# A change to a kernel

A Trainium2 kernel in raw Bass. Each change is traced through the code before it is run; then its result is given, and at the end why.

## The inputs

From the reference program:

~~~python
D_MODEL = 1024
BATCH = 1
SEQ = 512
DEPTH = 1
MEM_TOKENS = 256
D_FF = 2816
NORM_EPS = 1e-6
GDN_HEADS = 4
GDN_HEAD_DIM = 128
GDN_WIDTH = GDN_HEADS * GDN_HEAD_DIM
GDN_CONV = 4
GDN_CHUNK = 64
MOBA_HEADS = 4
MOBA_HEAD_DIM = 64
MOBA_WIDTH = MOBA_HEADS * MOBA_HEAD_DIM
MOBA_BLOCK = 256
MOBA_TOPK = 3
MOBA_Q_BLOCK = 128
MEM_HEADS = 4
MEM_HEAD_DIM = 64
MEM_WIDTH = MEM_HEADS * MEM_HEAD_DIM
D_MIX = GDN_WIDTH + MOBA_WIDTH + MEM_WIDTH
IN_SPLITS = (GDN_WIDTH, GDN_WIDTH, GDN_WIDTH, GDN_WIDTH, GDN_HEADS, GDN_HEADS,
             MOBA_WIDTH, MOBA_WIDTH, MOBA_WIDTH, MEM_WIDTH)
kernel_name = "hymba_gdn_moba_macaron_layer"
_drawn_inputs = setup_inputs
def setup_inputs(seed: int = 0) -> dict:
    key = jax.random.key(seed)
    ks = jax.random.split(key, 24)
    f32 = jnp.float32
    L = DEPTH
    d_in = sum(IN_SPLITS)
    def dense(k, fan_in, fan_out):
        return jax.random.normal(k, (L, fan_in, fan_out), f32) * fan_in ** -0.5
    def gain(k, n):
        return 1.0 + 0.02 * jax.random.normal(k, (L, n), f32)
    dt = jnp.exp(jax.random.uniform(ks[8], (L, GDN_HEADS), f32, math.log(1e-3), math.log(1e-1)))
    return {
        "x": jax.random.normal(ks[0], (BATCH, SEQ, D_MODEL), f32),
        "mem": jax.random.normal(ks[1], (BATCH, MEM_TOKENS, D_MODEL), f32),
        "ffn1_norm": gain(ks[2], D_MODEL),
        "ffn1_w_gate": dense(ks[3], D_MODEL, D_FF),
        "ffn1_w_up": dense(ks[4], D_MODEL, D_FF),
        "ffn1_w_down": dense(ks[5], D_FF, D_MODEL),
        "mix_norm": gain(ks[6], D_MODEL),
        "w_in": dense(ks[7], D_MODEL, d_in),
        "gdn_conv_w": jax.random.normal(ks[9], (L, GDN_CONV, 3 * GDN_WIDTH), f32) * GDN_CONV ** -0.5,
        "gdn_a_log": jnp.log(jax.random.uniform(ks[10], (L, GDN_HEADS), f32, 1.0, 16.0)),
        "gdn_dt_bias": dt + jnp.log(-jnp.expm1(-dt)),
        "gdn_out_norm": gain(ks[11], GDN_HEAD_DIM),
        "moba_q_norm": gain(ks[12], MOBA_HEAD_DIM),
        "moba_k_norm": gain(ks[13], MOBA_HEAD_DIM),
        "mem_norm": gain(ks[14], D_MODEL),
        "w_mem_kv": dense(ks[15], D_MODEL, 2 * MEM_WIDTH),
        "mem_q_norm": gain(ks[16], MEM_HEAD_DIM),
        "mem_k_norm": gain(ks[17], MEM_HEAD_DIM),
        "w_out": dense(ks[18], D_MIX, D_MODEL),
        "ffn2_norm": gain(ks[19], D_MODEL),
        "ffn2_w_gate": dense(ks[20], D_MODEL, D_FF),
        "ffn2_w_up": dense(ks[21], D_MODEL, D_FF),
        "ffn2_w_down": dense(ks[22], D_FF, D_MODEL),
    }
def setup_inputs(seed=0):
    import zlib
    import numpy as np
    out = dict(_drawn_inputs(seed))
    spreads = {}
    factors = {'ffn1_norm': 5.773,
     'mix_norm': 4.022,
     'gdn_out_norm': 20.352,
     'moba_q_norm': 196.241,
     'moba_k_norm': 144.86,
     'mem_norm': 32.981,
     'mem_q_norm': 27.458,
     'mem_k_norm': 33.616,
     'ffn2_norm': 34.517}
    for name, (base, spread) in spreads.items():
        noise = np.random.default_rng([zlib.crc32(name.encode()), seed]).standard_normal(out[name].shape)
        drawn = base * np.exp(spread * noise) if base else spread * noise
        out[name] = __import__('jax').numpy.asarray(drawn.astype(out[name].dtype))
    for name, factor in factors.items():
        out[name] = (out[name] * factor).astype(out[name].dtype)
    return out
~~~

## The kernel

This version passes the check below. Parts that the changes do not touch are left out, as marked.

~~~python
from contextlib import ExitStack
import concourse.bass as bass
from concourse import mybir
F32 = mybir.dt.float32
F32R = mybir.dt.float32r
ALU = mybir.AluOpType
ACT = mybir.ActivationFunctionType
AX = mybir.AxisListType
P = 128
T = 512
NC_ = T // P
D = 1024
KD = D // P
M = 256
MC = M // P
FG = 2816 // 256
H = 4
DH = 64
EPS = 1e-6
SCALE = DH ** -0.5
LEVELS = 7
SLOPES = [2.0 ** (-8.0 * (h + 1) / H) for h in range(H)]
U_FFN = [2, 2 + 3 * FG + 12 + 4]
U_FIRST, U_MEM = 0, 2
PIECES = [0, 2, 4, 6, 8]
NP = len(PIECES) - 1
U_IN = 2 + 3 * FG
U_OUT = U_IN + 12
UNITS = U_FFN[1] + 3 * FG
RAW = 2
RING = 3
EARLY = 4
C_ID, C_UP, C_ONE, C_NEG, C_LEV = 0, P, 2 * P, 3 * P, 4 * P
C_IDC = C_LEV + (LEVELS - 1) * DH
C_REL = C_IDC + DH
C_SEL = C_REL + T
C_N = C_SEL + 2
S_G1, S_GM, S_G2, S_GMEM = 0, KD, 2 * KD, 3 * KD
S_CONV = 4 * KD
S_OG = S_CONV + 12 * 4
S_MQ, S_MK, S_CQ, S_CK = S_OG + 1, S_OG + 2, S_OG + 3, S_OG + 4
S_ALOG = S_OG + 5
S_DT = S_ALOG + H
S_N = S_DT + H
def build(nc, stream, x_in, mem_in, ab_in, small_in, const_in, out):
    with ExitStack() as ctx:
        arena_bytes = 208 * 1024
        arena = ctx.enter_context(nc.sbuf_tensor("arena", [P, (arena_bytes - 600) // 4], F32))
        base = (nc.sbuf_base - arena_bytes + 600 + 255) // 256 * 256
        cursor = [base]
        def place(name, shape, dt=F32, at=None):
            size = 4
            for n in shape[1:]:
                size *= n
            if at is None:
                at = cursor[0]
                cursor[0] += (size + 31) // 32 * 32
            return nc.alloc_sbuf_tensor_at(name, shape, dt, offset=at), at, at + (size + 31) // 32 * 32
        def sem(name):
            return ctx.enter_context(nc.semaphore(name))
# ... lines 61 to 98 left out
        pt, pt_at, _ = place("pt", [P, NC_, H, P])
        xt, xt_at, _ = place("xt", [P, NC_, H, P])
        dec, dec_at, _ = place("dec", [P, H, P])
        at_, _, _ = place("at", [P, 2, H, P])
# ... lines 103 to 108 left out
        two = 2 * T * 4
        one = T * 4
# ... lines 111 to 143 left out
        psum = [ctx.enter_context(nc.psum_tensor(f"bank{i}", [P, T], F32)) for i in range(8)]
# ... lines 145 to 147 left out
        def level(l):
            return cst[:, C_LEV + l * DH:C_LEV + (l + 1) * DH]
        def over_heads(ap):
            return ap.unsqueeze(1).broadcast_to([P, H, DH])
        def heads(bank):
            return psum[bank][:, :].rearrange("p (h t) -> p h t", h=H)
        def blocks(bank):
            return psum[bank][:, 0:H * DH].rearrange("p (h t) -> p h t", h=H)
        half = (slice(0, DH), slice(DH, P))
        def turned(q, r):
            return slice(P * q + DH * r, P * q + DH * r + DH)
        def product(q, r):
            return slice(M + P * r + DH * q, M + P * r + DH * q + DH)
        S_AT = M + P
        def step(bank):
            return psum[bank][:, S_AT:S_AT + P].rearrange("p (q t) -> p q t", q=2)
        def col(c):
            return small[:, c:c + 1]
        (G_A, G_B, G_NEG, G_EXP, G_LN, G_G, G_EB, G_BETA, G_GC, G_GL, G_GT, G_EG, G_EGL, G_ET,
         G_RKB, G_SR) = range(16)
        G_GK = G_LN
        G_IRK, G_LB = G_NEG, G_EXP
        def gate(n, m=1):
            return gates[:, n:n + m, :]
        def gate_hc(n):
            return gates[:, n, :].rearrange("p (h c) -> p h c", h=H)
        def gcol(n, h, c):
            return gates[:, n, h * NC_ + c:h * NC_ + c + 1]
        cst_in, masks_in, small_sem, ab_sem, out_done = (
            sem(n) for n in ("cst_in", "masks_in", "small_sem", "ab_sem", "out_done"))
        mem_sems = [sem(f"mem_in{i}") for i in range(2)]
        w0_in = [sem(f"w0_in{i}") for i in range(NP - 1)]
        half_in = [sem(f"half_in{i}") for i in range(3)]
        warm_ready = sem("warm_ready")
        piece_hi, piece_lo = sem("piece_hi"), sem("piece_lo")
        gain_ready, cv_raw = sem("gain_ready"), sem("cv_raw")
        x_sem = [sem(f"x_in{i}") for i in range(NP)]
        raw_in = [sem(f"raw_in{i}") for i in range(RAW)]
        w_hi, w_lo, w_used = sem("w_hi"), sem("w_lo"), sem("w_used")
        cv_ready = sem("cv_ready")
        dve_chain = sem("dve_chain")
        ab_hi, ab_lo = sem("ab_hi"), sem("ab_lo")
        mem_hi, mem_lo, mem_sq, mem_sum, mem_stat = (
            sem(n) for n in ("mem_hi", "mem_lo", "mem_sq", "mem_sum", "mem_stat"))
        ck_ps, cv_ps, rm_ready = (sem(n) for n in ("ck_ps", "cv_ps", "rm_ready"))
        ck_raw, ck_sq, rmk_ready, ckbc_ps, ck_ready = (
            sem(n) for n in ("ck_raw", "ck_sq", "rmk_ready", "ckbc_ps", "ck_ready"))
        mean_ready, root_ready = sem("mean_ready"), sem("root_ready")
        a_hi, a_lo, sq_ready, stat_done = sem("a_hi"), sem("a_lo"), sem("sq_ready"), sem("stat_done")
        rtm_ready, rbc_ps, r_ready = sem("rtm_ready"), sem("rbc_ps"), sem("r_ready")
        gate_done, gate_scaled, silu_done, up_done = (
            sem(n) for n in ("gate_done", "gate_scaled", "silu_done", "up_done"))
        silu_scaled, h_done, h_hi, h_lo = sem("silu_scaled"), sem("h_done"), sem("h_hi"), sem("h_lo")
        down_done, x_added = sem("down_done"), sem("x_added")
        p_done, p_evac, conv_done, qkv_ready = sem("p_done"), sem("p_evac"), sem("conv_done"), sem("qkv_ready")
        sqk_ready, sqk_used, z_ready = sem("sqk_ready"), sem("sqk_used"), sem("z_ready")
        sqa_ready, sqa_used = sem("sqa_ready"), sem("sqa_used")
        ab_ps, ab_sb, ab_tm = sem("ab_ps"), sem("ab_sb"), sem("ab_tm")
        g_dve, g_act, g_pe = sem("g_dve"), sem("g_act"), sem("g_pe")
        gates_ready, rqk_ready, ratt_ready = sem("gates_ready"), sem("rqk_ready"), sem("ratt_ready")
        prep_ps = [sem(f"prep_ps{i}") for i in range(5)]
        dpre, dexp, eg_ready = sem("dpre"), sem("dexp"), sem("eg_ready")
        kt_ready, bv_ready, qe_ready, at_ready, pt_ready = (
            sem(n) for n in ("kt_ready", "bv_ready", "qe_ready", "at_ready", "pt_ready"))
        mkbc_ps, mk_ready = sem("mkbc_ps"), sem("mk_ready")
        b_ready, bt_ps, xt_ps, xt_sb, y_ps, y_sb, xyx_ps, x_upd = (
            sem(n) for n in ("b_ready", "bt_ps", "xt_ps", "xt_sb", "y_ps", "y_sb", "xyx_ps", "x_upd"))
        sum_ready = sem("sum_ready")
        s_ps, nm_ready, exp_done, pr_ready, pt_ps, pt_sb, pv_done, yb_hi, yb_lo = (
            sem(n) for n in ("s_ps", "nm_ready", "exp_done", "pr_ready", "pt_ps", "pt_sb", "pv_done",
                             "yb_hi", "yb_lo"))
        ks_ps, r_sb, v_ps, v_sb, o_ps, o_sb, kv_ps, s_upd = (
            sem(n) for n in ("ks_ps", "r_sb", "v_ps", "v_sb", "o_ps", "o_sb", "kv_ps", "s_upd"))
        o_stat, ro_ready, obc_ps, y_tm, y_hi, y_lo = (
            sem(n) for n in ("o_stat", "ro_ready", "obc_ps", "y_tm", "y_hi", "y_lo"))
        wo_ps, xo_added = sem("wo_ps"), sem("xo_added")
        def wslice(parts, u, k, c0, n, width):
            s = u % RING
            return parts[:, s, k * width + c0:k * width + c0 + n]
        LAST = LEVELS - 1
        def n_x(pair, l, j):
            return 4 * (LEVELS * pair + l) + 2 * j
        def n_b(pair, l, j):
            return 2 * (LAST * pair + l) + j
        def n_t(pair, l, j):
            return 2 * (LEVELS * pair + l - 1) + j
        def n_last(pair, j):
            return 2 * (LEVELS * pair + LAST - 1) + 2 * j + 2
        def n_y(pair, l, j):
            return 2 * (LAST * pair + l - 1) + j
        STAT_BANKS = [(6, 7), (4, 5), (4, 5)]
        PREP_BANKS = [(3, 4, 5, 6), (3, 4, 5, 6), (7, 2, 1, 0), (7, 4, 5, 6)]
        MK_BANKS = (3, 6)
        INV_BANKS = [((3, 4), (5, 6)), ((4, 5), (6, 7))]
        def in_bank(q):
            return q % 4 if q < 16 else (q - 16) % 3
        A_PREP, A_LEVEL0, A_LEVEL, A_SCAN = 0, 4, 5, 19
        jobs = [(kind, h, c) for c in range(NC_) for kind in ("moba", "mem") for h in range(H)]
        NJ = len(jobs)
        JC = 2 * H
        block = ctx.enter_context(nc.Block())
        @block.sync
        def _(sp):
            def part(u, c0, c1, done):
                sp.dma_start(raw[:, u % RAW, c0:c1], stream[u:u + 1, :, c0:c1].rearrange("o p n -> (o p) n")
                             ).then_inc(done, 16)
            sp.dma_start(small[:], small_in).then_inc(small_sem, 16)
            for i in range(NP):
                k0, k1 = PIECES[i], PIECES[i + 1]
                part(0, 256 * k0, 256 * k1, w0_in[i] if i < NP - 1 else raw_in[0])
                sp.dma_start(x[:, k0:k1, :], x_in[:, k0:k1, :]).then_inc(x_sem[i], 16)
# ... lines 259 to 272 left out
            with sp.Fori(2, UNITS // RAW) as i:
                for s in range(RAW):
                    sp.wait_ge(w_lo, RAW * i + (s + 1 - RAW))
                    sp.dma_start(raw[:, s, :], stream[bass.ds(i * RAW + s, 1), :, :].rearrange("o p n -> (o p) n")
                                 ).then_inc(raw_in[s], 16)
            for d in range(KD):
                sp.wait_ge(x_added, 2 * KD * FG - KD + d + 1)
                sp.dma_start(out[:, d, :], x[:, d, :]).then_inc(out_done, 16)
            sp.wait_ge(out_done, 16 * KD)
        @block.gpsimd
        def _(pool):
            period = RAW * RING
            MIX = U_IN // period * period + period
            MIX_END = (U_OUT + 2) // period * period + period
            def split(u, count):
                pool.wait_ge(w_hi, count + 1)
                nc.gpsimd.tensor_tensor(wlo[:, u % RING, :], raw[:, u % RAW, :],
                                        whi[:, u % RING, :].bitcast(F32), ALU.subtract).then_inc(w_lo, 1)
            nc.gpsimd.memset(warm[:].bitcast(F32), 0.0).then_inc(warm_ready, 1)
            pool.wait_ge(w_lo, EARLY)
            for s in range(EARLY, period):
                split(s, s)
            with pool.Fori(1, MIX // period) as i:
                for s in range(period):
                    split(s, i * period + s)
            def masks(pair, l):
                for j in range(2):
                    if l == 0:
                        pool.wait_ge(at_ready, 2 * (2 * pair + j + 1))
                        if pair == 1:
                            pool.wait_ge(w_used, U_OUT)
                    elif l == 1:
                        pool.wait_ge(bt_ps, 2 * pair + j + 1)
                    else:
                        pool.wait_ge(y_ps, n_y(pair, l - 1, j) + 1)
                    nc.gpsimd.tensor_tensor(bm[pair][:, j, :, :], at_[:, j, :, 0:DH], over_heads(level(l)),
                                            ALU.mult).then_inc(b_ready, 1)
            pool.wait_ge(masks_in, 16)
            for u in range(MIX, U_IN + 12):
                if u == U_IN + 2:
                    pool.wait_ge(sum_ready, 2)
                split(u, u)
            for l in range(LAST):
                masks(0, l)
                if l in (3, 5):
                    u = U_OUT + (l - 3) // 2
                    split(u, u)
            for l in range(LAST):
                masks(1, l)
            for u in range(U_OUT + 2, MIX_END):
                split(u, u)
            with pool.Fori(MIX_END // period, UNITS // period) as i:
                for s in range(period):
                    split(s, i * period + s)
        @block.scalar
        def _(act):
            A = nc.scalar
            def weight_hi(u, count=None, loads=None):
                count = u if count is None else count
                loads = u // RAW if loads is None else loads
                act.wait_ge(raw_in[u % RAW], loads * 16 + 16)
                if not (isinstance(count, int) and count < RING):
                    act.wait_ge(w_used, count + (1 - RING))
                A.activation(whi[:, u % RING, :], raw[:, u % RAW, :], ACT.Copy).then_inc(w_hi, 1)
            def sqrt(n, width):
                act.wait_ge(mean_ready, n + 1)
                A.activation(root[:, 0:width], msq_[:, 0:width], ACT.Sqrt).then_inc(root_ready, 1)
            def x_parts(stage, gain, ready, unit=None):
                for d in range(KD):
                    if d == 3 and unit is not None:
                        weight_hi(unit)
                    ready(d)
                    x_high(stage, gain, d)
                    x_square(stage, d)
            def part_hi(u, c0, c1, landed, count, done):
                act.wait_ge(landed, count)
                A.activation(whi[:, u % RING, c0:c1], raw[:, u % RAW, c0:c1], ACT.Copy).then_inc(done, 1)
            def x_high(stage, gain, d):
                A.activation(x_hi[stage][:, d, :], x[:, d, :], ACT.Copy, scale=col(gain + d)).then_inc(a_hi, 1)
            def x_square(stage, d):
                A.activation(x_sq[stage][:, d, :], x[:, d, :], ACT.Square).then_inc(sq_ready, 1)
            for i in range(NP):
                k0, k1 = PIECES[i], PIECES[i + 1]
                if i < NP - 1:
                    part_hi(0, 256 * k0, 256 * k1, w0_in[i], 16, piece_hi)
                else:
                    part_hi(0, 256 * k0, 256 * k1, raw_in[0], 16, w_hi)
                if i == 0:
                    act.wait_ge(small_sem, 16)
                act.wait_ge(x_sem[i], 16)
# ... lines 363 to 388 left out
            def ffn_last(f, units):
                n0, u0 = 2 * FG * f, U_FFN[f]
                i = FG - 1
                for a in range(2):
                    act.wait_ge(gate_scaled, 2 * i + (n0 + a + 1))
                    A.activation(gbuf[:, a, :], gbuf[:, a, :], ACT.Silu).then_inc(silu_done, 1)
                act.wait_ge(w_used, 3 * i + (u0 - 1))
                for a in range(2):
                    act.wait_ge(h_done, 2 * i + (n0 + a + 1))
                    A.activation(hhi[:, a, :], gbuf[:, a, :], ACT.Copy).then_inc(h_hi, 1)
                for u in units:
                    weight_hi(u)
# ... lines 401 to 406 left out
                    def hi(m):
                        v = u0 + 3 * b + m
                        weight_hi(v, 6 * j + v, 3 * j + v // RAW)
# ... lines 410 to 420 left out
            for n in range(9):
# ... lines 422 to 433 left out
                for q in (2 * n, 2 * n + 1):
                    if q < 12:
                        act.wait_ge(conv_done, q + 1)
                        A.activation(qkv[:, q, :], cout[:, q % 2, :], ACT.Silu).then_inc(qkv_ready, 1)
                        if q < 8:
                            if q >= 4:
                                act.wait_ge(sqk_used, q - 3)
                            act.wait_ge(qkv_ready, q + 1)
                            A.activation(sqk[:, q % 4, :], qkv[:, q, :], ACT.Square).then_inc(sqk_ready, 1)
# ... lines 443 to 458 left out
            def prep_decay(c):
                g = PREP_BANKS[c][0]
                act.wait_ge(dpre, c + 1)
                A.activation(dec[:], dec[:], ACT.Exp).then_inc(dexp, 1)
                A.activation(heads(g), heads(g), ACT.Exp).then_inc(eg_ready, 1)
            def prep_keys(c):
                act.wait_ge(prep_ps[3], c + 1)
                for h in range(H):
                    A.activation(kt[:, c, h, :], heads(PREP_BANKS[c][1])[:, h, :], ACT.Copy,
                                 scale=gcol(G_ET, h, c)).then_inc(kt_ready, 1)
                act.wait_ge(prep_ps[4], c + 1)
                for h in range(H):
                    A.activation(qkv[:, 8 + h, c * P:(c + 1) * P], heads(PREP_BANKS[c][2])[:, h, :],
                                 ACT.Copy, scale=gcol(G_IRK, h, c)).then_inc(bv_ready, 1)
            def level_copy(pair, l, j):
                t, y = INV_BANKS[pair][j]
                if l < LAST:
                    act.wait_ge(y_ps, n_y(pair, l, j) + 1)
                    A.activation(ty[pair][:, j, 0:M + P], psum[t][:, 0:M + P], ACT.Copy).then_inc(xt_sb, 1)
                    A.activation(ty[pair][:, j, M + P:T], psum[y][:, M:M + P], ACT.Copy).then_inc(y_sb, 1)
                else:
                    act.wait_ge(xt_ps, 2 * pair + j + 1)
                    for r in reversed(half):
                        A.activation(xt[r, 2 * pair + j, :, r], blocks(t)[r, :, :], ACT.Copy).then_inc(xt_sb, 1)
                    act.wait_ge(y_ps, n_y(pair, l, j) + 1)
                    A.activation(ty[pair][half[1], j, 0:M], psum[y][half[1], 0:M], ACT.Copy).then_inc(y_sb, 1)
            def weights_out(a):
                kind, h, c = jobs[a]
# ... lines 487 to 497 left out
            def attention(s):
                if 2 <= s < NJ + 2:
                    kind, h, c = jobs[s - 2]
                    n = c + 1 if kind == "moba" else MC
                    act.wait_ge(pt_ps, s - 1)
                    A.activation(ptr[(s - 2) % 3][:, 0:n, :], heads(2)[:, 0:n, :], ACT.Copy).then_inc(pt_sb, 1)
                if s < NJ:
                    weights_out(s)
                if s >= JC + 2 and (s - 2) % JC == 0:
                    c = (s - 2) // JC - 1
                    act.wait_ge(pv_done, JC // 2 * (c + 1))
                    A.activation(ahi[:, 4:8, c * P:(c + 1) * P], heads(3), ACT.Copy).then_inc(yb_hi, 1)
# ... lines 510 to 571 left out
        def _(dve):
            V = nc.vector
            links = [0]
            def link(ins):
                links[0] += 1
                ins.then_inc(dve_chain, 1)
                dve.wait_ge(dve_chain, links[0])
            def mean(n, src, dst, scale):
                V.tensor_scalar(dst, src, scale, EPS, ALU.mult, ALU.add).then_inc(mean_ready, 1)
                dve.wait_ge(mean_ready, n + 1)
            def rsqrt(n, width, dst, done):
                m, y, t, i0 = msq_[:, 0:width], root[:, 0:width], newt[:, 0:width], inv0[:, 0:width]
                dve.wait_ge(root_ready, n + 1)
                link(V.reciprocal(i0, y))
                link(V.scalar_tensor_tensor(out=t, in0=m, scalar=-0.5, in1=i0, op0=ALU.mult, op1=ALU.mult))
                link(V.tensor_tensor(t, t, i0, ALU.mult))
                V.scalar_tensor_tensor(out=dst, in0=t, scalar=1.5, in1=i0, op0=ALU.add,
                                       op1=ALU.mult).then_inc(done, 1)
            def x_low(stage, gain, d):
                dve.wait_ge(a_hi, KD * stage + d + 1)
                V.scalar_tensor_tensor(out=x_lo[stage][:, d, :], in0=x[:, d, :], scalar=col(gain + d),
                                       in1=x_hi[stage][:, d, :].bitcast(F32), op0=ALU.mult,
                                       op1=ALU.subtract).then_inc(a_lo, 1)
            def sum_tiles(sq, done):
                link(V.tensor_tensor(sq[:, 0:4, :], sq[:, 0:4, :], sq[:, 4:8, :], ALU.add))
                link(V.tensor_tensor(sq[:, 0:2, :], sq[:, 0:2, :], sq[:, 2:4, :], ALU.add))
                V.tensor_tensor(sq[:, 0, :], sq[:, 0, :], sq[:, 1, :], ALU.add).then_inc(done, 1)
# ... lines 599 to 617 left out
            def part_lo(u, c0, c1, split, count, done):
                dve.wait_ge(split, count)
                V.tensor_tensor(wlo[:, u % RING, c0:c1], raw[:, u % RAW, c0:c1],
                                whi[:, u % RING, c0:c1].bitcast(F32), ALU.subtract).then_inc(done, 1)
            def mem_low(k0, k1):
                for k in range(k0, k1):
                    dve.wait_ge(mem_hi, k + 1)
                    V.scalar_tensor_tensor(out=memlo[:, k, :], in0=memx[:, k, :], scalar=col(S_GMEM + k),
                                           in1=memhi[:, k, :].bitcast(F32), op0=ALU.mult,
                                           op1=ALU.subtract).then_inc(mem_lo, 1)
# ... lines 628 to 641 left out
            def mem_sums():
                dve.wait_ge(mem_sq, 1)
                link(V.tensor_tensor(memsq[:, 0:4, :], memsq[:, 0:4, :], memsq[:, 4:8, :], ALU.add))
                link(V.tensor_tensor(memsq[:, 0:2, :], memsq[:, 0:2, :], memsq[:, 2:4, :], ALU.add))
                V.tensor_tensor(msum[:, :], memsq[:, 0, :], memsq[:, 1, :], ALU.add).then_inc(mem_sum, 1)
# ... lines 647 to 667 left out
            def ck_finish():
                dve.wait_ge(ckbc_ps, 1)
                dve.wait_ge(ck_raw, 2)
                V.scalar_tensor_tensor(out=ck[:].rearrange("p j t -> p (j t)"), in0=psum[5][:],
                                       scalar=gain_qk[:, 1:2], in1=ck[:].rearrange("p j t -> p (j t)"),
                                       op0=ALU.mult, op1=ALU.mult).then_inc(ck_ready, 1)
# ... lines 674 to 687 left out
            def ffn_low(n_of, b):
                for a in range(2):
                    dve.wait_ge(h_hi, n_of(a) + 1)
                    V.tensor_tensor(hlo[:, 2 * b + a, :], gbuf[:, a, :], hhi[:, 2 * b + a, :].bitcast(F32),
                                    ALU.subtract).then_inc(h_lo, 1)
            def ffn_add(before, d):
                dve.wait_ge(down_done, before + (d + 1))
                V.scalar_tensor_tensor(out=x[:, d, :], in0=psum[4 + d % 4][:], scalar=0.5, in1=x[:, d, :],
                                       op0=ALU.mult, op1=ALU.add).then_inc(x_added, 1)
# ... lines 697 to 727 left out
            def evacuate(q, dst):
                dve.wait_ge(p_done, q + 1)
                V.tensor_tensor(dst, psum[in_bank(q)][:], rbc[:], ALU.mult).then_inc(p_evac, 1)
            def conv(q):
                o, i = cout[:, q % 2, :], cin[:, q % 2, :]
                dve.wait_ge(p_evac, q + 1)
                if q >= 2:
                    dve.wait_ge(qkv_ready, q - 1)
                w = S_CONV + 4 * q
                link(V.tensor_scalar(o, i[:, 0:T], col(w), None, ALU.mult))
                for j in (1, 2):
                    link(V.scalar_tensor_tensor(out=o, in0=i[:, j:j + T], scalar=col(w + j), in1=o,
                                                op0=ALU.mult, op1=ALU.add))
                V.scalar_tensor_tensor(out=o, in0=i[:, 3:3 + T], scalar=col(w + 3), in1=o,
                                       op0=ALU.mult, op1=ALU.add).then_inc(conv_done, 1)
# ... lines 743 to 750 left out
            V.tensor_copy(abt[:, :], psum[6][0:8, :]).then_inc(ab_sb, 1)
            dve.wait_ge(sqk_used, 8)
            mean(4, psum[7][:, 0:32], msq_[:, 0:32], 1.0)
            dve.wait_ge(conv_done, 12)
# ... lines 755 to 799 left out
            def mv_evacuate(c):
                dve.wait_ge(p_done, 18 + c + 1)
                V.tensor_scalar(mv[:, c, :], psum[in_bank(18 + c)][:, 0:M], rtm[:, 1, c:c + 1], None,
                                ALU.mult).then_inc(p_evac, 1)
            def prep_decay(c):
                dve.wait_ge(prep_ps[0], c + 1)
                if c >= 1:
                    dve.wait_ge(at_ready, 2 * c)
                    dve.wait_ge(pt_ready, c)
                for h in range(H):
                    i = V.scalar_tensor_tensor(out=dec[:, h, :], in0=heads(PREP_BANKS[c][0])[:, h, :],
                                               scalar=gcol(G_GK, h, c), in1=negmask, op0=ALU.subtract, op1=ALU.add)
                i.then_inc(dpre, 1)
            def prep(c):
                gb, _, kb, qb = PREP_BANKS[c]
                dve.wait_ge(dexp, c + 1)
                if c >= 2:
                    dve.wait_ge(b_ready, n_b(1, 0, 0))
                    dve.wait_ge(y_ps, n_y(0, LAST, c % 2) + 1)
                dve.wait_ge(prep_ps[1], c + 1)
                V.tensor_tensor(at_[half[0], c % 2, :, :], heads(kb)[half[0], :, :], dec[half[0], :, :],
                                ALU.mult).then_inc(at_ready, 1)
                V.tensor_tensor(at_[half[1], c % 2, :, 0:DH], heads(kb)[half[1], :, half[1]],
                                dec[half[1], :, half[1]], ALU.mult).then_inc(at_ready, 1)
                dve.wait_ge(prep_ps[2], c + 1)
                V.tensor_tensor(pt[:, c, :, :], heads(qb), dec[:], ALU.mult).then_inc(pt_ready, 1)
                dve.wait_ge(eg_ready, c + 1)
                V.tensor_tensor(qkv[:, 0:H, c * P:(c + 1) * P], qkv[:, 0:H, c * P:(c + 1) * P], heads(gb),
                                ALU.mult).then_inc(qe_ready, 1)
            def level_zero(pair):
                for j in range(2):
                    dve.wait_ge(bt_ps, 2 * pair + j + 1)
                    V.tensor_tensor(xn[pair][:, j, :, :], over_heads(cst[:, C_IDC:C_IDC + DH]),
                                    blocks(INV_BANKS[pair][j][1]), ALU.subtract).then_inc(x_upd, 2)
            def level_update(pair, l):
                for j in range(2):
                    x_j = xn[pair][:, j, :, :]
                    y = INV_BANKS[pair][j][1]
                    dve.wait_ge(xyx_ps, n_y(pair, l, j) + 1)
                    if l < LAST:
                        dve.wait_ge(x_upd, n_x(pair, l - 1, j) + 2)
                        for e in range(2):
                            V.tensor_tensor(x_j[:, e::2, :], x_j[:, e::2, :], step(INV_BANKS[pair][j][e]),
                                            ALU.subtract).then_inc(x_upd, 1)
                    else:
                        V.tensor_scalar(xt[half[0], 2 * pair + j, :, half[1]], blocks(y)[half[0], :, :], -1.0, None,
                                        ALU.mult).then_inc(x_upd, 2)
            def row_max(a):
                kind, h, c = jobs[a]
                m4 = slice(a % 4, a % 4 + 1)
                dve.wait_ge(s_ps, a + 1)
                if kind == "moba":
                    w = P * (c + 1)
                    r = ratt[:, h // 2, c, h % 2:h % 2 + 1]
                    rel = cst[:, C_REL + T - w:C_REL + T]
                    link(V.scalar_tensor_tensor(out=prob[a % 4][:, 0:w], in0=psum[a % 2][:, 0:w], scalar=r,
                                                in1=rel, op0=ALU.mult, op1=ALU.add))
                    link(V.tensor_reduce(rowmax[:, m4], prob[a % 4][:, 0:w], AX.X, ALU.max))
                    V.tensor_scalar(negmax[:, m4], rowmax[:, m4], -SLOPES[h], None, ALU.mult).then_inc(nm_ready, 1)
                else:
                    r = ratt[:, 4 + h // 2, c, h % 2:h % 2 + 1]
                    link(V.tensor_reduce(rowmax[:, m4], psum[a % 2][:, 0:M], AX.X, ALU.max))
                    V.tensor_scalar(negmax[:, m4], rowmax[:, m4], r, -1.0, ALU.mult,
                                    ALU.mult).then_inc(nm_ready, 1)
            def attention(s):
                if s < NJ and s % 2 == 0:
                    row_max(s)
                    row_max(s + 1)
                if s < NJ:
                    kind, h, c = jobs[s]
                    w = P * (c + 1) if kind == "moba" else M
                    m4 = slice(s % 4, s % 4 + 1)
                    dve.wait_ge(exp_done, s + 1)
                    link(V.reciprocal(rowinv[:, m4], rowsum[:, m4]))
                    V.tensor_scalar(prob[s % 4][:, 0:w], prob[s % 4][:, 0:w], rowinv[:, m4], None,
                                    ALU.mult).then_inc(pr_ready, 1)
                if s >= JC + 3 and (s - 3) % JC == 0:
                    c = (s - 3) // JC - 1
                    dve.wait_ge(yb_hi, c + 1)
                    V.tensor_tensor(alo[:, 4:8, c * P:(c + 1) * P], heads(3),
                                    ahi[:, 4:8, c * P:(c + 1) * P].bitcast(F32), ALU.subtract).then_inc(yb_lo, 1)
            for c in range(2):
                prep_decay(c)
                prep(c)
                mv_evacuate(2 * c)
                mv_evacuate(2 * c + 1)
            dve.wait_ge(sqa_used, 6)
            mean(5, psum[7][:, 0:48], msq_[:, 0:48], 1.0 / DH)
            level_zero(0)
            rsqrt(5, 48, ratt[:].rearrange("p t c e -> p (t c e)"), ratt_ready)
            dve.wait_ge(ratt_ready, 1)
            for h in range(H):
                for t0, s in ((0, SCALE / SLOPES[h]), (4, SCALE)):
                    r = ratt[:, t0 + h // 2, :, h % 2]
                    link(V.tensor_scalar(r, r, s, None, ALU.mult))
            for l in range(1, LEVELS):
                if l <= 4:
                    evacuate(21 + l, z[:, l - 1, :])
                level_update(0, l)
                if l == LAST - 1:
                    prep_decay(2)
            prep(2)
            prep_decay(3)
            for t in range(2):
                dve.wait_ge(mkbc_ps, t + 1)
                V.scalar_tensor_tensor(out=mk[:, t, :], in0=psum[MK_BANKS[t]][:], scalar=gain_qk[:, 0:1],
                                       in1=mk[:, t, :], op0=ALU.mult, op1=ALU.mult).then_inc(mk_ready, 1)
            attention(A_PREP)
            attention(A_PREP + 1)
            prep(3)
            for a in range(A_PREP + 2, A_LEVEL0):
                attention(a)
            level_zero(1)
            attention(A_LEVEL0)
            for l in range(1, LEVELS):
                attention(A_LEVEL + 2 * (l - 1))
                level_update(1, l)
                attention(A_LEVEL + 2 * (l - 1) + 1)
            attention(A_SCAN - 2)
            attention(A_SCAN - 1)
            for a in range(A_SCAN, NJ + 4):
                if a >= A_SCAN + 4 * NC_:
                    attention(a)
                    continue
                c, s = (a - A_SCAN) // 4, (a - A_SCAN) % 4
                if s == 1 and c >= 1:
                    dve.wait_ge(ks_ps, c)
                    if c >= 2:
                        dve.wait_ge(v_ps, c)
                    for h in range(H):
                        V.scalar_tensor_tensor(out=rsb[:, h, :], in0=heads(4)[:, h, :], scalar=gcol(G_SR, h, c),
                                               in1=qkv[:, 8 + h, c * P:(c + 1) * P], op0=ALU.mult,
                                               op1=ALU.add).then_inc(r_sb, 1)
                if s == 3 and c < NC_ - 1:
                    dve.wait_ge(kv_ps, c + 1)
                    if c == 0:
                        V.tensor_copy(state[:, 1, :, :], heads(7)).then_inc(s_upd, 4)
                    else:
                        dve.wait_ge(s_upd, 4 * c)
                        for h in range(H):
                            V.scalar_tensor_tensor(out=state[:, (c + 1) % 2, h, :], in0=state[:, c % 2, h, :],
                                                   scalar=gcol(G_EGL, h, c), in1=heads(7)[:, h, :],
                                                   op0=ALU.mult, op1=ALU.add).then_inc(s_upd, 1)
                attention(a)
# ... lines 944 to 977 left out
        def _(pe):
            E = nc.tensor
            def split_product(dst, w, act_, n, last, flip=False, used=0):
                terms = ((w[0], act_[0]), (w[0], act_[1]), (w[1], act_[0]))
                if flip:
                    terms = tuple((b, a) for a, b in terms)
                for i, (a, b) in enumerate(terms):
                    ins = E.matmul(dst, a, b, start=(n == 0 and i == 0), stop=(n == last and i == 2))
                    if used and i == 0:
                        ins.then_inc(w_used, int(used))
                return ins
            def wparts(u, k, c0, n, width):
                return wslice(whi, u, k, c0, n, width), wslice(wlo, u, k, c0, n, width)
            def x_stats(stage):
                pe.wait_ge(sum_ready, stage + 1)
                for c in range(NC_):
                    i = E.matmul(psum[STAT_BANKS[stage][0]][:, c:c + 1], x_sq[stage][:, 0, c * P:(c + 1) * P], ones[:, 0:1],
                                 start=True, stop=True)
                    if c == 0 and stage > 0:
                        i.then_inc(w_used, 1)
                i.then_inc(stat_done, 1)
            def spread(bank, c0, column):
                return E.matmul(psum[bank][:, c0:c0 + P], column, ident, start=True, stop=True)
            def spread_pair(bank, c0, two, used=False):
                for e in range(2):
                    i = E.matmul(psum[bank][e * DH:(e + 1) * DH, c0:c0 + P], two[:, e:e + 1].broadcast_to([P, DH]),
                                 ident, start=True, stop=True)
                    if used and e == 0:
                        i.then_inc(w_used, 1)
                return i
            def x_spread(stage):
                pe.wait_ge(rtm_ready, stage + 1)
                for c in range(NC_):
                    i = spread(STAT_BANKS[stage][1], c * P, rtm[:, stage, c:c + 1].broadcast_to([P, P]))
                i.then_inc(rbc_ps, 1)
# ... lines 1013 to 1040 left out
            def mem_stats():
                pe.wait_ge(mem_sum, 1)
                pe.wait_ge(ck_sq, 2)
                for c in range(MC):
                    E.matmul(psum[7][:, c:c + 1], msum[:, c * P:(c + 1) * P], ones[:, 0:1], start=True, stop=True)
                for j in range(2):
                    for c in range(MC):
                        n = 4 + 2 * (j * MC + c)
                        i = E.matmul(psum[7][:, n:n + 2], mksq[:, j, c * P:(c + 1) * P], headsel,
                                     start=True, stop=True)
                i.then_inc(mem_stat, 1)
            def ck_spread():
                pe.wait_ge(rmk_ready, 2)
                pe.wait_ge(r_ready, 2)
                for j in range(2):
                    for c in range(MC):
                        i = spread_pair(5, j * M + c * P, rmk[:, j, c, :])
                i.then_inc(ckbc_ps, 1)
            def up_tile(u, a, bank, done, free=None, used=False, stage=0):
                if free is not None:
                    pe.wait_ge(*free)
                for k in range(KD):
                    i = split_product(psum[bank][:], wparts(u, k, a * P, P, 256),
                                      (x_hi[stage][:, k, :], x_lo[stage][:, k, :]), k, KD - 1, used=used and k == 0)
                return i.then_inc(done, 1)
            def down(u, b, free):
                for d in range(KD):
                    if d >= 4:
                        pe.wait_ge(x_added, free + (d - 3))
                    for k in range(2):
                        i = split_product(psum[4 + d % 4][:], wparts(u, k, d * P, P, D),
                                          (hhi[:, 2 * b + k, :], hlo[:, 2 * b + k, :]), k, 1,
                                          used=d == 0 and k == 0)
                    i.then_inc(down_done, 1)
# ... lines 1075 to 1142 left out
            def in_tile(q, n, a):
                if q >= 4:
                    pe.wait_ge(p_evac, q - 3 if q < 19 else q - 2)
                up_tile(U_IN + n, a, in_bank(q), p_done, used=n >= 2 and a == 0)
            def mv_tile(c):
                q = 18 + c
                pe.wait_ge(p_evac, q - 3 if q < 19 else q - 2)
                for k in range(KD):
                    i = split_product(psum[in_bank(q)][:, 0:M], wparts(U_IN + 9, k, 0, M, 256),
                                      (ahi[:, k, c * P:(c + 1) * P], alo[:, k, c * P:(c + 1) * P]),
                                      k, KD - 1, flip=True, used=c == 0 and k == 0)
                i.then_inc(p_done, 1)
            def att_stats(t):
                pe.wait_ge(sqa_ready, t + 1)
                if t == 0:
                    pe.wait_ge(mean_ready, 5)
                for c in range(NC_):
                    m = 2 * (t * NC_ + c)
                    i = E.matmul(psum[7][:, m:m + 2], sqa[:, t % 4, c * P:(c + 1) * P], headsel,
                                 start=True, stop=True)
                i.then_inc(sqa_used, 1)
            for n in range(9):
# ... lines 1165 to 1181 left out
                if 2 <= n < 6:
                    for t in (2 * n - 4, 2 * n - 3):
                        pe.wait_ge(sqk_ready, t + 1)
                        for c in range(NC_):
                            m = t * NC_ + c
                            i = E.matmul(psum[7][:, m:m + 1], sqk[:, t % 4, c * P:(c + 1) * P], ones[:, 0:1],
                                         start=True, stop=True)
                        i.then_inc(sqk_used, 1)
                if n == 5:
                    pe.wait_ge(ab_lo, 1)
# ... lines 1192 to 1208 left out
            def prep_decay(c):
                if c == 0:
                    pe.wait_ge(gates_ready, 1)
                    pe.wait_ge(p_evac, 16)
                    pe.wait_ge(qkv_ready, 12)
                elif c == 2:
                    pe.wait_ge(mean_ready, 6)
                else:
                    pe.wait_ge(qe_ready, c)
                for h in range(H):
                    i = E.matmul(heads(PREP_BANKS[c][0])[:, h, :], gcol(G_G, h, c).broadcast_to([P, P]), upper,
                                 start=True, stop=True)
                i.then_inc(prep_ps[0], 1)
            def prep(c):
                cs = slice(c * P, (c + 1) * P)
                gb, _, kb, qb = PREP_BANKS[c]
                if c >= 1:
                    pe.wait_ge(kt_ready, 4 * c)
                    pe.wait_ge(bv_ready, 4 * c)
                    pe.wait_ge(pt_ready, c)
                for h in range(H):
                    i = E.matmul(heads(kb)[:, h, :], qkv[:, 4 + h, cs], qkv[:, 4 + h, cs], start=True, stop=True)
                i.then_inc(prep_ps[1], 1)
                for h in range(H):
                    i = E.matmul(heads(qb)[:, h, :], qkv[:, 4 + h, cs], qkv[:, h, cs], start=True, stop=True)
                i.then_inc(prep_ps[2], 1)
            def prep_turn(c):
                cs = slice(c * P, (c + 1) * P)
                _, rb, kb, _ = PREP_BANKS[c]
                for h in range(H):
                    i = E.transpose(heads(rb)[:, h, :], qkv[:, 4 + h, cs], ident)
                i.then_inc(prep_ps[3], 1)
                pe.wait_ge(at_ready, 2 * (c + 1))
                for h in range(H):
                    i = E.transpose(heads(kb)[:, h, :], qkv[:, 8 + h, cs], ident)
                i.then_inc(prep_ps[4], 1)
            def level_zero(pair):
                c = 2 * pair + 2
                pe.wait_ge(kt_ready, 4 * c)
                pe.wait_ge(bv_ready, 4 * c)
                pe.wait_ge(pt_ready, c)
                pe.wait_ge(qe_ready, c)
                for j in range(2):
                    pe.wait_ge(b_ready, n_b(pair, 0, j) + 1)
                    for h in range(H):
                        for r in half:
                            i = E.matmul(blocks(INV_BANKS[pair][j][1])[r, h, :], bm[pair][r, j, h, :], ident[r, r],
                                         start=True, stop=True)
                    i.then_inc(bt_ps, 1)
            def level_first(pair, l):
                for j in range(2):
                    t, y = INV_BANKS[pair][j]
                    pe.wait_ge(x_upd, n_x(pair, l - 1, j) + 2)
                    if l < LAST:
                        pe.wait_ge(b_ready, n_b(pair, l, j) + 1)
                        for q in range(2):
                            for r in range(2):
                                for e in range(2):
                                    E.matmul(psum[(t, y)[r]][half[e], product(q, 0)], bm[pair][half[r], j, 2 * q + e, :],
                                             xn[pair][half[r], j, 2 * q + e, :], start=True, stop=True)
                        for q in range(2):
                            i = E.transpose(psum[t][:, P * q:P * q + P],
                                            xn[pair][:, j, 2 * q:2 * q + 2, :].rearrange("p h t -> p (h t)"), ident)
                    else:
                        for h in range(H):
                            for r in half:
                                i = E.matmul(blocks(t)[r, h, :], xn[pair][r, j, h, :], ident[r, r],
                                             start=True, stop=True)
                        i.then_inc(xt_ps, 1)
                        for h in range(H):
                            i = E.matmul(blocks(y)[half[1], h, :], at_[half[0], j, h, half[1]],
                                         xn[pair][half[0], j, h, :], start=True, stop=True)
                    i.then_inc(y_ps, 1)
            def level_second(pair, l):
                for j in range(2):
                    t, y = INV_BANKS[pair][j]
                    pe.wait_ge(xt_sb, n_t(pair, l, j) + 1 if l < LAST else n_last(pair, j))
                    pe.wait_ge(y_sb, n_y(pair, l, j) + 1)
                    if l < LAST:
                        for q in range(2):
                            for r in range(2):
                                for e in range(2):
                                    i = E.matmul(step((t, y)[e])[half[r], q, :], ty[pair][half[e], j, turned(q, r)],
                                                 ty[pair][half[e], j, product(q, r)], start=True, stop=True)
                    else:
                        for h in range(H):
                            i = E.matmul(blocks(y)[half[0], h, :], ty[pair][half[1], j, DH * h:DH * h + DH],
                                         xt[half[1], 2 * pair + j, h, half[1]], start=True, stop=True)
                    i.then_inc(xyx_ps, 1)
            def scores(a):
# ... lines 1299 to 1355 left out
            for l in range(1, LEVELS):
                level_first(0, l)
                if l <= 4:
                    n = 10 + (l - 1) // 2
                    pe.wait_ge(w_lo, U_IN + n + 1)
                    in_tile(21 + l, n, (l - 1) % 2)
                if l == LAST - 1:
                    prep_decay(2)
                if l == LAST:
                    pe.wait_ge(p_evac, 26)
                    prep(2)
# ... lines 1367 to 1372 left out
            for t in range(2):
                for c in range(NC_):
                    i = spread_pair(MK_BANKS[t], c * P, ratt[:, 2 + t, c, :], used=t == 0 and c == 0)
                i.then_inc(mkbc_ps, 1)
            pe.wait_ge(mk_ready, 2)
            pe.wait_ge(pt_ready, 3)
            pe.wait_ge(bv_ready, 12)
            pe.wait_ge(kt_ready, 12)
            pe.wait_ge(ck_ready, 1)
            pe.wait_ge(cv_ready, MC)
            attention(A_PREP)
            attention(A_PREP + 1)
            prep(3)
            attention(A_PREP + 2)
            prep_turn(3)
            for a in range(A_PREP + 3, A_LEVEL0):
                attention(a)
            level_zero(1)
            attention(A_LEVEL0)
            for l in range(1, LEVELS):
                level_first(1, l)
                attention(A_LEVEL + 2 * (l - 1))
                level_second(1, l)
                attention(A_LEVEL + 2 * (l - 1) + 1)
            attention(A_SCAN - 2)
            attention(A_SCAN - 1)
            pe.wait_ge(xt_sb, n_last(1, 1))
            pe.wait_ge(x_upd, n_x(2, 0, 0))
            for a in range(A_SCAN, NJ + 4):
                if a >= A_SCAN + 4 * NC_:
                    attention(a)
                    continue
                c, s = (a - A_SCAN) // 4, (a - A_SCAN) % 4
                attention(a)
                cs = slice(c * P, (c + 1) * P)
                if s == 0 and c >= 1:
                    pe.wait_ge(s_upd, 4 * c)
                    for h in range(H):
                        i = E.matmul(heads(4)[:, h, :], qkv[:, 4 + h, cs], state[:, c % 2, h, :],
                                     start=True, stop=True)
                    i.then_inc(ks_ps, 1)
                if s == 1:
                    if c >= 1:
                        pe.wait_ge(r_sb, 4 * c)
                    for h in range(H):
                        rhs = rsb[:, h, :] if c >= 1 else qkv[:, 8 + h, cs]
                        E.matmul(heads(5)[half[0], h, :], xt[half[0], c, h, half[0]], rhs[half[0], :],
                                 start=True, stop=True)
                        i = E.matmul(heads(5)[half[1], h, :], xt[:, c, h, half[1]], rhs, start=True, stop=True)
                    i.then_inc(v_ps, 1)
                if s == 2:
                    pe.wait_ge(v_sb, c + 1)
                    if c < NC_ - 1:
                        for h in range(H):
                            i = E.matmul(heads(7)[:, h, :], kt[:, c, h, :], vsb[:, h, :], start=True, stop=True)
                        i.then_inc(kv_ps, 1)
                    if c >= 1:
                        pe.wait_ge(o_sb, 2 * c)
                    for h in range(H):
                        if c >= 1:
                            E.matmul(heads(6)[:, h, :], state[:, c % 2, h, :], qkv[:, h, cs], start=True,
                                     stop=False)
                        i = E.matmul(heads(6)[:, h, :], vsb[:, h, :], pt[:, c, h, :], start=(c == 0), stop=True)
                    i.then_inc(o_ps, 1)
            pe.wait_ge(o_sb, 8)
            for h in range(H):
                for c in range(NC_):
                    m = h * NC_ + c
                    i = E.matmul(psum[0][:, m:m + 1], qkv[:, H + h, c * P:(c + 1) * P], ones[:, 0:1],
                                 start=True, stop=True)
            i.then_inc(o_stat, 1)
            order = [4, 5, 6, 7, 0, 1, 2, 3]
            def out_terms(d, ks, used=0):
                for k in ks:
                    terms = split_product(psum[4 + d % 4][:], wparts(U_OUT + d // 2, k, (d % 2) * P, P, 256),
                                          (ahi[:, k, :], alo[:, k, :]), order.index(k), KD - 1,
                                          used=used if k == order[0] else 0)
                return terms
            pe.wait_ge(w_lo, U_OUT + 2)
            pe.wait_ge(yb_lo, NC_)
            for d in range(2):
                out_terms(d, order[:4])
            pe.wait_ge(ro_ready, 1)
            for h in range(H):
                for c in range(NC_):
                    i = spread(h, c * P, gcol(G_B, h, c).broadcast_to([P, P]))
                i.then_inc(obc_ps, 1)
            for d in range(2, 4):
                out_terms(d, order[:4])
            for k in order[4:]:
                pe.wait_ge(y_lo, k + 1)
# ... lines 1464 to 1485 left out
        same = (row[:, None] // (2 * s)) == (m[None, :] // (2 * s))
# ... lines 1487 to 1493 left out
def columns(w, start, n):
    return w[:, start:start + n].reshape(KD, P, n).transpose(1, 0, 2).reshape(P, KD * n)
def kernel(**inputs):
# ... lines 1497 to 1500 left out
    def ffn_units(g, u, d):
        def down(i):
            return d[256 * i:256 * (i + 1)].reshape(2, P, D).transpose(1, 0, 2).reshape(P, 2 * D)
        units = [columns(g, 0, 256), columns(u, 0, 256)]
        for i in range(1, FG):
            units += [columns(g, 256 * i, 256), columns(u, 256 * i, 256), down(i - 1)]
        return units + [down(FG - 1)]
# ... lines 1508 to 1514 left out
    def per_partition(v):
        return v.reshape(-1, P).T
# ... lines 1517 to 1531 left out
    args = [nc.dram_tensor(k, v.shape, F32, kind="ExternalInput").ap() for k, v in arrays.items()]
    args.append(nc.dram_tensor("out", (P, KD, T), F32, kind="ExternalOutput").ap())
# ... lines 1534 to 1537 left out
~~~

## The check

Each version is built for the chip and then run in the instruction-level simulator with its race detector on. The run must end, and the outputs must be finite and agree with the reference within bounds. A version can fail by a data race, a semaphore race, a deadlock, NaN or inf, wrong values, a read of memory that it has not written, or a refusal by the build. The simulator fills memory that was never written with NaN and refuses most reads of bytes that still belong to an earlier tile. The race detector takes semaphore waits and drains, with what follows from them, as order. Queue order serves between TensorE's matmuls and transposes, except in the row-tile case below; on another engine it does not order a compute instruction's write after an earlier compute instruction's read, whatever the distance. It also counts as data races, when nothing orders them, two engines on one PSUM bank and 32-partition quadrant, reads included; two matmuls from different row tiles of one tiling mode into one bank and quadrant; and two Pool instructions in which different Q7 cores both read or both write the same 16 partitions, the cores being counted from each operand's start partition. A wait on an engine's compute instruction covers its earlier compute instructions. Most reads of SBUF or PSUM bytes last written under another tensor's name are refused, padding included.

## Change 1, to the kernel above

~~~diff
--- before.py
+++ after.py
@@ -213,6 +213,7 @@
         b_ready, bt_ps, xt_ps, xt_sb, y_ps, y_sb, xyx_ps, x_upd = (
             sem(n) for n in ("b_ready", "bt_ps", "xt_ps", "xt_sb", "y_ps", "y_sb", "xyx_ps", "x_upd"))
         sum_ready = sem("sum_ready")
+        corner_zero = sem("corner_zero")
         s_ps, nm_ready, exp_done, pr_ready, pt_ps, pt_sb, pv_done, yb_hi, yb_lo = (
             sem(n) for n in ("s_ps", "nm_ready", "exp_done", "pr_ready", "pt_ps", "pt_sb", "pv_done",
                              "yb_hi", "yb_lo"))
@@ -312,11 +313,15 @@
                 if u == U_IN + 2:
                     pool.wait_ge(sum_ready, 2)
                 split(u, u)
+            pool.wait_ge(sqk_used, 8)
+            nc.gpsimd.memset(xt[half[1], 0:2, :, half[0]], 0.0).then_inc(corner_zero, 1)
             for l in range(LAST):
                 masks(0, l)
                 if l in (3, 5):
                     u = U_OUT + (l - 3) // 2
                     split(u, u)
+            pool.wait_ge(y_ps, n_y(0, LAST, 1) + 1)
+            nc.gpsimd.memset(xt[half[1], 2:4, :, half[0]], 0.0).then_inc(corner_zero, 1)
             for l in range(LAST):
                 masks(1, l)
             for u in range(U_OUT + 2, MIX_END):
@@ -1412,13 +1417,12 @@
                                      start=True, stop=True)
                     i.then_inc(ks_ps, 1)
                 if s == 1:
+                    pe.wait_ge(corner_zero, c // 2 + 1)
                     if c >= 1:
                         pe.wait_ge(r_sb, 4 * c)
                     for h in range(H):
                         rhs = rsb[:, h, :] if c >= 1 else qkv[:, 8 + h, cs]
-                        E.matmul(heads(5)[half[0], h, :], xt[half[0], c, h, half[0]], rhs[half[0], :],
-                                 start=True, stop=True)
-                        i = E.matmul(heads(5)[half[1], h, :], xt[:, c, h, half[1]], rhs, start=True, stop=True)
+                        i = E.matmul(heads(5)[:, h, :], xt[:, c, h, :], rhs, start=True, stop=True)
                     i.then_inc(v_ps, 1)
                 if s == 2:
                     pe.wait_ge(v_sb, c + 1)
~~~

### Trace

1. Hunks in order.
- Hunk 1 adds the semaphore `corner_zero`.
- Hunk 2 adds two Pool memsets: `xt[half[1], 0:2, :, half[0]]` behind `sqk_used >= 8`, and `xt[half[1], 2:4, :, half[0]]` behind `y_ps >= n_y(0, LAST, 1) + 1`. Each increments `corner_zero` by 1.
- Hunk 3 adds `pe.wait_ge(corner_zero, c // 2 + 1)` and replaces two matmuls per head with one over `heads(5)[:, h, :]`, `xt[:, c, h, :]` and the full `rhs`.

2. Are all four corners of `xt[:, c, h, :]` written before the merged read? ACT writes `xt[r, 2 * pair + j, :, r]` (both diagonals). DVE writes `xt[half[0], 2 * pair + j, :, half[1]]`. The fourth corner, partitions 64-127 by columns 0-63, is written by the memsets under the name `xt`, for c = 0,1 and c = 2,3. PE's `xt_sb >= n_last(1, 1)` and `x_upd >= n_x(2, 0, 0)` stay in front of the loop and order the other three.

3. Is the product unchanged? out = lhsT.T @ rhs. Output rows 0-63 equal `xt[0:64, 0:64].T @ rhs[0:64]` plus the zero corner times `rhs[64:128]`. `rhs[64:128]` was already read by the old second matmul, whose result reaches the output, so it is finite and the added term is 0. Rows 64-127 use `xt[:, half[1]]` as before. Shapes are K = 128, M = 128, N = 128, with 128 fp32 columns of bank 5. Each head has `start=True, stop=True`, so clearing the written bits loses no open sum. `v_ps` still rises once per c.

4. `corner_zero` values. c = 0,1 wait for 1; c = 2,3 wait for 2. Can the second increment meet the wait for 1 alone? Between the memsets Pool issues `masks(0, l)`, incrementing `b_ready`. PE's `level_first(0, 1..5)` waits on `b_ready`, then raises `y_ps`. The second memset waits `y_ps >= n_y(0, 6, 1) + 1 = 2*5 + 1 + 1 = 12`. A wait on a Pool instruction covers its earlier ones, so memset 1 completes before memset 2 starts. For the wait of 1, `level_zero(1)` already waits on `b_ready` from `masks(1, 0)`, which follows both memsets, so both increments precede it.

5. Deadlock? `sqk_used` rises twice for each of n = 2..5 on PE, reaching 8. Pool arrives there after `split` up to `U_IN + 11` = 46, and PE's n ≤ 5 needs only earlier units. `y_ps` = 12 needs `level_first(0, 6)`, j = 1. It needs Pool's `masks(0, 0..5)` and the splits, all issued earlier. `masks(1, 0)` waits `at_ready >= 6`, from DVE `prep(2)`, which waits `y_ps >= 11`. j = 1 of the last level waits only `x_upd >= n_x(0, 5, 1) + 2`, a pair-0 count. No cycle forms.

6. Who else uses these bytes when the memsets run? `place("xt", ...)` returns `xt_at`, and tensors may be placed there in lines 111 to 143, which are left out; that is not guessed at. The printed timing gives the following.
- The first printed write to `xt[:, 0:2]` comes at `level_copy(0, LAST)`, far after memset 1. `sqk_used >= 8` ends PE's reads of `sqk`, and these follow ACT's last `sqk` write through `sqk_ready`. So `sqk` is finished at memset 1.
- Pool also has `sum_ready >= 2` behind it, and `w_hi` up to 47 covers earlier ACT work.
- `y_ps >= 12` covers every PE read of `bm[0]`, `xn[0]` and `at_` for pair 0, and DVE updates through level 5.
- It does not cover `level_second(0, LAST)` reading `ty[0]`, nor ACT's last `ty[0]` write, which follows `y_ps`. No printed line puts `ty[0]` on `xt[:, 2:4]`.

7. Pool neighbours. Memset 1 starts at partition 64, so counting from the start gives cores 0-3 on partitions 64-127. `masks` and `split` start at partition 0 and use cores 4-7 for those partitions. Does the rule on different cores writing the same 16 partitions apply? The Trainium skill (GPSIMD Engine Reference) states that consecutive Pool instructions form no barrier between cores. No wait separates memset 1 from `masks(0, 0)` on Pool's own count, nor memset 2 from `masks(1, 0)`. The printed operands differ in bytes: `xt` against `bm`, `wlo`. If the rule needs shared bytes, this closes. Read literally, on partitions alone, both write partitions 64-127 from different cores and it fires. The check's text states partitions only, without bytes. Before memset 1, `split(46)` writes `wlo` on all partitions, and `sqk_used >= 8` does not cover it. So three unordered neighbour pairs match the rule as worded.

8. Removed matmul. It carried no wait and no increment. Its K = 64 tile goes with it, which leaves the matmuls in front of `v_ps` with full-array writes of bank 5. The memset is fp32 into SBUF, legal for Pool.

9. Weighing. Values, counts and deadlock close in steps 2 to 5. The aliasing question of step 6 rests on unseen lines and is only possible. Step 7 rests on printed lines: a Pool write starting at partition 64, unordered against `split(46)` and `masks(0, 0)` writes starting at partition 0. This holds on every schedule and is met at memset 1. The forecast is a data race between Pool instructions, with a pass as the alternative if shared bytes are required.

Verdict before the run: it fails with a data race (chance of passing: 42 in 100).

### Result

The version failed with a data race.

~~~text
RaceCondition: Serialization hazard (Pool instruction with Q7 core 4 writing SBUF partitions 64-79 then Pool instruction with Q7 core 0 writing SBUF partitions 64-79): the earlier instruction is Pool instruction #49 and engine Pool is only synchronized with Pool instructions through #47 when the current instruction issues; two Q7 cores both reading, or both writing, the same 16 SBUF partitions at the same time can corrupt data and hang the Pool engine (seen on trn2 hardware). Make the Pool engine wait for the earlier instruction's completion before it issues the current one.
Earlier instruction:
I-255 :  PL TensorTensor wait:S[w_hi]>=47 out=[dt.float32r@wlo_54_set+2048:[[6144, 128], [1, 2048]]] in=[dt.float32@raw_52_set:[[4096, 128], [1, 2048]], dt.float32@whi_53_set+2048:[[6144, 128], [1, 2048]]] op=AluOpType.subtract  update:S[w_lo]++1
Current instruction:
I-257 :  PL Memset wait:S[sqk_used]>=8 out=[dt.float32@xt_86_set+131072:[[2048, 64], [128, 8], [1, 64]]] mode=Const constant=0  update:S[corner_zero]++1
~~~

## Trying a fix

Step 7 found it: I-255 is `split(46)` (`w_hi` >= 47, core 4), Pool instruction #49; I-257 is the first `memset`, core 0. Pool is synchronized only through #47. Pool must wait for its own completions before and after both memsets.

~~~diff
--- before.py
+++ after.py
@@ -315,5 +315,7 @@
                 split(u, u)
             pool.wait_ge(sqk_used, 8)
+            pool.wait_ge(w_lo, U_IN + 12)
             nc.gpsimd.memset(xt[half[1], 0:2, :, half[0]], 0.0).then_inc(corner_zero, 1)
+            pool.wait_ge(corner_zero, 1)
             for l in range(LAST):
                 masks(0, l)
@@ -322,5 +324,7 @@
                     split(u, u)
             pool.wait_ge(y_ps, n_y(0, LAST, 1) + 1)
+            pool.wait_ge(w_lo, U_OUT + 2)
             nc.gpsimd.memset(xt[half[1], 2:4, :, half[0]], 0.0).then_inc(corner_zero, 1)
+            pool.wait_ge(corner_zero, 2)
             for l in range(LAST):
                 masks(1, l)
~~~

`w_lo` reaches 47 with `split(46)` and 49 with `split(48)`, the last Pool instruction before each memset; `corner_zero` 1 and 2 close the pairs with the masks behind. All four counts come from Pool instructions already issued, so no new cycle arises. The remaining risk is a tensor placed over `xt` in left-out lines, still in use at a memset, which the first message could have hidden. A pass is more likely. Chance of passing: 77 in 100.

The patched version passed the check.

The run confirms the repair: the patched version passed, though not on a chip. It cures the fault and keeps both Pool memsets and the merged matmul. "All four counts come from Pool instructions already issued" is loose on `w_lo`: Pool splits only from `EARLY`, so 4 of its increments are not Pool's, and `pool.wait_ge(w_lo, EARLY)` already takes them. It gives up the memsets' overlap with neighbouring Pool work. No wait was tested alone.

## Why change 1 failed

The check's rule decides the case: two unordered Pool instructions must not both read, or both write, the same 16 partitions from different Q7 cores, counted from each operand's start partition; bytes need not be shared. Before the change the printed `split` and `masks` operands all started at partition 0, so one core kept each 16 partitions. The message says such a pair can corrupt data and hang Pool on trn2.

The trace in hindsight. Step 7 decided it and named the reported pair. One count there is false: "three unordered neighbour pairs". Those three stand, but a fourth was missed: `split(U_OUT + 1)`, issued just before memset 2, is not covered by the wait `y_ps >= 12`, since no printed wait on the way to that count takes its `w_lo` increment. The run reported only the first pair; the patched version orders all four. The result settles step 7's doubt: shared bytes are not required. Step 6 left open what is placed over `xt`; the patched version keeps both memsets at their points on Pool and passes, so no such conflict showed there. The same run bears out steps 2 and 3 and the counts and the absence of a deadlock in steps 4 and 5, with the added waits in place.

To carry over. When a change adds a Pool instruction whose operand starts at another partition than those of the Pool instructions around it, check the ones before and after it. Where different Q7 cores both read, or both write, the same 16 partitions, the later instruction must be ordered after the completion of the earlier one, even on different tensors.
